# A change to a kernel

A Trainium2 kernel in raw Bass. Each change is traced through the code before it is run; then its result is given, and at the end why.

## The inputs

From the reference program:

~~~python
D_MODEL = 1024
BATCH = 1
SEQ = 512
DEPTH = 2
N_META = 16
N_A_LAYERS = DEPTH // 2
N_B_LAYERS = DEPTH - N_A_LAYERS
NORM_EPS = 1e-6
GDN_QK_HEADS = 8
GDN_V_HEADS = 16
GDN_DK = 128
GDN_DV = 128
GDN_CONV = 4
GDN_CHUNK = 64
GDN_QK_W = GDN_QK_HEADS * GDN_DK
GDN_V_W = GDN_V_HEADS * GDN_DV
GDN_CONV_W = 2 * GDN_QK_W + GDN_V_W
GDN_IN_W = GDN_CONV_W + GDN_V_W + 2 * GDN_V_HEADS
MLA_HEADS = 16
MLA_NOPE = 128
MLA_ROPE = 64
MLA_V = 128
MLA_Q_RANK = 256
MLA_KV_RANK = 128
MLA_QK = MLA_NOPE + MLA_ROPE
MLA_V_W = MLA_HEADS * MLA_V
MLA_IN_W = MLA_Q_RANK + MLA_V_W
ROPE_THETA = 10000.0
Q_BLOCK = 128
DEPTH_2 = 1
CTX_LEN = 256
GRID_W = 64
EPS = 1e-6
MIX_WIDTH = D_MODEL
GLA_WIDTH = MIX_WIDTH // 2
DIFF_WIDTH = MIX_WIDTH - GLA_WIDTH
GLA_HEADS = 4
GLA_DV = GLA_WIDTH // GLA_HEADS
GLA_DK = GLA_DV // 2
GLA_QK = GLA_HEADS * GLA_DK
GLA_GATE_RANK = 16
GLA_GATE_NORM = 16.0
GLA_CHUNK = 64
DIFF_HEADS = 4
DIFF_DV = DIFF_WIDTH // DIFF_HEADS
DIFF_DH = DIFF_DV // 2
def setup_inputs(seed=0):
    out = dict(first_inputs(seed))
    for name, value in second_inputs(seed + 1).items():
        if name != "x":
            out[name + "_2"] = value
    return out
def setup_inputs(seed=0):
    import zlib
    import numpy as np
    out = dict(_drawn_inputs(seed))
    spreads = {}
    factors = {'post_norm': 2.68,
     'gdn_out_norm': 2.867,
     'kv_norm': 4.585,
     'kv_latent_norm': 3.91,
     'mla_q_latent_norm': 8.0,
     'ctx_2': 2.813,
     'b_mod_2': 7.285,
     'norm1_g_2': 8.0,
     'gla_gate_up_2': 3.482,
     'gla_gate_bias_2': 8.0,
     'gla_norm_g_2': 8.0,
     'diff_q_norm_g_2': 8.0,
     'diff_k_norm_g_2': 8.0,
     'diff_lambda_q_2': 64.0,
     'diff_lambda_k_2': 8.0,
     'diff_norm_g_2': 64.0,
     'norm2_g_2': 8.0}
    for name, (base, spread) in spreads.items():
        noise = np.random.default_rng([zlib.crc32(name.encode()), seed]).standard_normal(out[name].shape)
        drawn = base * np.exp(spread * noise) if base else spread * noise
        out[name] = __import__('jax').numpy.asarray(drawn.astype(out[name].dtype))
    for name, factor in factors.items():
        out[name] = (out[name] * factor).astype(out[name].dtype)
    return out
~~~

## The kernel

This version passes the check below. Parts that the changes do not touch are left out, as marked.

~~~python
from contextlib import ExitStack
import concourse.bass as bass
import numpy as np
from concourse import mybir
F32 = mybir.dt.float32
ALU = mybir.AluOpType
ACT = mybir.ActivationFunctionType
AX = mybir.AxisListType
P = 128
D = 1024
KD = D // P
SEQ = 512
# ... lines 13 to 19 left out
QK_HEADS, V_HEADS = 8, 16
# ... lines 21 to 24 left out
MATS = 2 * NCH
# ... lines 26 to 117 left out
REUSED = {
# ... lines 119 to 121 left out
    "xm_d": ("silu", 32), "te": ("r_d", 8), "dnln": ("dt_d", 8),
# ... lines 123 to 125 left out
 "gde": ("invP", 48), "kdd_d": ("invT", 104), "snap_d": ("conv", 32),
# ... lines 127 to 130 left out
    "gsil": ("h_out", 16), "gfin": ("hn0", 8), "fs_d": ("mx", 64), "sqa_d": ("msq", 8), "gsum": ("vec_tr", 1), "fp_d": ("pn", 64), "fv_d": ("pt", 64), "ft_d": ("tr", 64),
# ... lines 132 to 145 left out
def two_blocks(nc, t):
    ctx = ExitStack()
    with ctx:
# ... lines 149 to 153 left out
        res = sb("res", KD * L)
# ... lines 155 to 208 left out
        pre = [scr[:, k * (L + 3):(k + 1) * (L + 3)] for k in range(2)]
# ... lines 210 to 215 left out
        R = [scr[:, a + k * 2 * L:a + (k + 1) * 2 * L] for k in range(8)]
# ... lines 217 to 222 left out
        Ub = [R[5][0:C], res[0:C, 2 * L:4 * L]]
# ... lines 224 to 226 left out
        T64 = res[0:64, 4 * L:4 * L + MATS * 64]
# ... lines 228 to 230 left out
        knat = scr[0:C, a + 18 * L:a + 18 * L + NCH * P]
        a += 18 * L + NCH * P
        oraw = scr[:, a:a + 2 * L]
        r2 = scr[:, a + 2 * L:a + 4 * L]
        assert a + 4 * L <= SCR_N
        vnat = big[0:C, V_HEADS * L:V_HEADS * L + 12 * P]
        modrow = big[:, V_HEADS * L + 12 * P + 512:V_HEADS * L + 12 * P + 512 + 6 * P]
        Sst = [hn_all[:, KD * L + 512 + k * 256:KD * L + 768 + k * 256] for k in range(2)]
        tbuf = hn_all[0:C, KD * L + 1024:KD * L + 1280]
        vkb = hn_all[0:C, KD * L + 1280:KD * L + 1536]
        hcb = [hn_all[0:C, KD * L + x:KD * L + x + 60].rearrange("p (k c h) -> p k c h", k=5, h=2) for x in (1536, 1620)]
        gl = hn_all[:, KD * L + 1600:KD * L + 1612]
        vnb = [big[0:C, V_HEADS * L + 1536 + k * 256:V_HEADS * L + 1792 + k * 256] for k in range(2)]
        def mat(ap, m):
            return ap[:, m * C:(m + 1) * C]
        ROWS = [slice(0, B32), slice(B32, 2 * B32), slice(2 * B32, C)]
        def blk(ap, m, r, q):
            return ap[r, m * C + q.start:m * C + q.stop]
        def blks(ap, r, q):
            return ap.rearrange("p (m n) -> p m n", m=MATS)[r, :, q]
        HAB = "ab"
        OUT_MEANS = ("ms0a", "ms0b", "ms1a", "ms1b")
        SCAN_SIDE = ("v1a", "v1b", "z0a", "z0b", "z1a", "z1b")
        EARLY = 12
        EARLY_ROWS = ("w0a", "w0b", "w1a", "w1b")
        LAST_SIDE = ("z1a", "z1b", "w1a", "w1b")
        def beside(i, l, part):
            nxt = i + 1 < QK_HEADS
            def q(name, a, b):
                if nxt:
                    return [(name, i + 1, a, b)]
                row = {"qa": ("w0a", 0), "qb": ("w0a", 6), "ka": ("w0b", 0), "kb": ("w0b", 6)}[name]
                return [(row[0], i, row[1] + 3 * a // 4, row[1] + 3 * b // 4)]
            v0 = lambda h, a, b: [("v0" + h, i + 1, a, b)] if nxt else [("z0" + h, i, a, b)]
            g = lambda name: [(name, i + 1, 0, 1)] if nxt else []
            own = lambda name: [(name, i, 0, 1)]
            out = lambda name: [(name, i - 1, 0, 1)] if i > 0 else []
            return {(1, 0): q("qa", 0, 4) + own("v0na"), (1, 1): q("qa", 4, 8) + own("m0") + own("v0nb"),
                    (2, 0): q("qb", 0, 4) + out("ms0a") + own("v1na"), (2, 1): q("qb", 4, 8) + out("ms0b") + own("v1nb"),
                    (3, 0): q("ka", 0, 4) + g("g0a") + own("m1") + out("ms1a"), (3, 1): q("ka", 4, 8) + g("g0b") + out("ms1b"),
                    (4, 0): q("kb", 0, 4) + g("g1a") + own("kna"), (4, 1): q("kb", 4, 8) + g("g1b") + own("knb"),
                    (5, 0): v0("a", 0, 4), (5, 1): v0("a", 4, 8), (6, 0): own("m2") + v0("b", 0, 4),
                    (6, 1): v0("b", 4, 8) + own("mt")}[l, part]
        def scan_side(i):
            if i + 1 == QK_HEADS:
# ... lines 276 to 282 stand in the diff
                for part_ in range(2):
                    SIDE += [(x, n_) for x, n_, _, b_ in beside(i_, l_, part_)
                             if b_ == (KD if x in DENSE else EARLY if x in EARLY_ROWS else 1)]
            SIDE += scan_side(i_)
        SIDE += [(x, QK_HEADS - 1) for x in OUT_MEANS]
        SIDES = len(SIDE)
        assert SIDES == GDN_SIDES
        NUMBER = {x: k + 1 for k, x in enumerate(SIDE)}
# ... lines 291 to 297 stand in the diff
                BANK[x_] = 5
            elif x_[0] == "mt":
                BANK[x_], small_ = 3, 1
            else:
                BANK[x_] = 3 + small_ % 3
                small_ += 1
        def side_no(name, n):
            return NUMBER[name, n]
        def side_bank(name, n):
            return BANK[name, n]
        def before(name, n):
            k = side_no(name, n) - 2
            while k >= 0 and BANK[SIDE[k]] != BANK[name, n]:
                k -= 1
            return SIDE[k] if k >= 0 else None
        def gate_no(name, n):
            return 5 * n + 2 * int(name[1]) + HAB.index(name[2]) + 1
        names = """const_in vec_in x_in vec_tr vec_ev x_tr x_ev c_act sq0_done ms0 rstd0 hn0 ba_mm ba_ev gate_gc
            s0 s1 s2 wm_in side_mm side_ev conv silu sq_d r_d gincl_d dperm dsc dtr dnsq
            dmin_d dt_d qk_d kk oss dnr lam_e nprep attn_d gscan invA invB invP invT ks_d t_d w_d vn_d vk_d ds_d
            st_d o_d oe_d sqo_d sso r2_d og_d act_chain dve_chain act_g dve_g go0 go1 go2 go3 gout
            gout_ev go_sq go_acc go_ms go_rstd gres mres act_chain2 dve_chain2 msq mms mrstd mhn md_in md_mm
            krt krf krr lat latsq lms lrs latn mh0 mh1 pj pev ex sc mx pn pt tr pv ogm zs act_chain3 dve_chain3
            cx_in ii0 ii1 ii2 ii3 small_in tab2_in dat doe osr glog_e gln gdx knat2_d gds gexp_in gexp gqk
            gpair gmask gattn mix_d wo_in0 wo_in1 wo_mm x1_d sq3_d ms3 rs3_d mt3_d xm2_d fi0 fi1 fi_mm hid_d
            sg_d fo0 fo1 fo_mm xo_d xo_tr ob_d out_st go_t csil_z rev rr km_d h_out h_in""".split()
        s = {n: sem(n) for n in names}
        s.update({n: s[old] for n, (old, _) in REUSED.items()})
        def up(name, n):
            return s[name], n + REUSED.get(name, (None, 0))[1] + (name in CREDITED)
        def credit(eng, names):
            for name in names:
                eng.sem_inc(s[name], 1)
        spill = nc.dram_tensor("h_spill", (P, KD * L), F32, kind="Internal").ap()
        w_gdn = t["gdn_w_in"][0].rearrange("(k p) n -> p k n", p=P)
        w_mod = t["w_mod_2"][0].rearrange("(k p) n -> p k n", p=P)
        def wslot(k, n, kt=KD):
            return slot[k][:, 0:kt * n].rearrange("p (k n) -> p k n", k=kt)
        act_link = dve_link = None
        block = ctx.enter_context(nc.Block())
        def gemm_out_load(sp, m):
            wv = t["gdn_w_out"][0].rearrange("(k p) n -> p k n", p=P)
            sp.dma_start(wslot(m % 4, P, 16), wv[:, :, m * P:(m + 1) * P]).then_inc(s["go%d" % (m % 4)], 16)
        def gemm_out_pe(pe, src, banks, early, late):
# ... lines 342 to 415 left out
                nc.vector.tensor_tensor(h[:, m, :], h[:, m, :], gtmp[:, m, 0:width], ALU.add).then_inc(s[n + "res"], 1)
# ... lines 417 to 465 left out
        PIECES = [(0, "z"), (0, "ka"), (0, "kb"), (0, "v0"), (0, "v1"), (0, "vm"), (0, "qn"), (0, "qr")]
        for h_ in range(1, MLA_HEADS):
            PIECES += [(h_, "z"), (h_, "qn"), (h_, "qr"), (h_, "ka"), (h_, "kb")]
# ... lines 469 to 474 left out
        def piece_bank(n):
# ... lines 476 to 478 left out
            return {"z": 7, "qn": 6, "qr": 7, "ka": 6, "kb": 7, "v0": 6, "v1": 7, "vm": 6}[kind]
# ... lines 480 to 522 left out
        def mla_pe(pe):
# ... lines 524 to 551 left out
            def piece(h, kind, part=None):
# ... lines 553 to 558 left out
                if last and part != 1:
                    if kind == "qn" and h >= 2:
                        pe.wait_ge(*up("ogm", h - 1))
                    elif PIECES[last - 1][1] == "qr":
# ... lines 563 to 572 left out
                elif kind in ("qn", "qr"):
# ... lines 574 to 576 left out
                elif kind in ("ka", "kb"):
                    x = slice(0, KEYS[1]) if kind == "ka" else slice(KEYS[1], L)
                    ins = mm(PS[:, b_, 0:x.stop - x.start], wkv_pair(p)[:, j, 0:P], ckv[:, x], start=True, stop=True)
                elif kind == "vm":
# ... lines 581 to 596 left out
            for kind in ("ka", "kb", "v0", "v1", "vm"):
# ... lines 598 to 602 left out
            def score(n, q):
# ... lines 604 to 606 left out
                elif n > 0:
# ... lines 608 to 638 left out
            for n in range(MLA_HEADS):
# ... lines 640 to 661 left out
                if nxt:
                    piece(n + 1, "qr")
                    piece(n + 1, "ka")
# ... lines 665 to 669 left out
                if nxt:
                    piece(n + 1, "kb")
# ... lines 672 to 708 left out
        def mla_act(act):
# ... lines 710 to 734 left out
            def piece(h, kind):
# ... lines 736 to 742 left out
                elif kind == "qn":
                    ins = A(qn_b[j], PS[:, b_, :], ACT.Copy)
                elif kind in ("ka", "kb"):
                    x = slice(0, KEYS[1]) if kind == "ka" else slice(KEYS[1], L)
                    ins = A(kn_b[j][:, x], PS[:, b_, 0:x.stop - x.start], ACT.Copy)
                elif kind == "vm":
# ... lines 749 to 770 left out
            for kind in ("z", "ka", "kb", "v0", "v1", "vm", "qn"):
                piece(0, kind)
            for n in range(MLA_HEADS):
# ... lines 774 to 785 left out
                if nxt:
                    piece(n + 1, "ka")
                turned(n, 0)
                if nxt:
                    piece(n + 1, "kb")
# ... lines 791 to 986 left out
        halves_ = [("tile", 31 + k_ // 2, 4 * (k_ % 2), 4 * (k_ % 2) + 4) for k_ in range(20)]
# ... lines 988 to 1007 left out
        for x_ in ORDER:
            if x_[0] == "tile" and x_[3] == KD:
                begun_ += 1
            if x_[0] == "merge_a":
                MERGE_BANK.append(2 + (begun_ + 1) % 2)
                MERGE_TE.append(begun_)
                MERGE_NEXT[begun_ + 1] = x_[1] + 1
# ... lines 1015 to 1017 left out
        for x_ in ORDER:
            PAIR_USES += {"lam": lambda x: [("lam", 0, "lam_d", 1)], "glog": lambda x: [("glog", x[1], "glog_e", x[1] + 1)],
# ... lines 1020 to 1025 left out
                      "perm": lambda x: [("perm", x[1], "drope", 2 * x[1] + 2)]}.get(x_[0], lambda x: [])(x_)
        masked_, copied_ = 1, 0
        for k_, x_ in enumerate(PAIR_USES):
            if x_[0] == "lv":
                if LV[x_[1]][1] < 5:
                    masked_ += 1
                    PAIR_USES[k_] = x_ + ("gmask", masked_)
                else:
                    copied_ += 1
                    PAIR_USES[k_] = x_ + ("gcopy", copied_)
        PAIR_AT = {x_[0:2]: k_ for k_, x_ in enumerate(PAIR_USES)}
# ... lines 1037 to 1102 left out
        def b2_pe(pe):
# ... lines 1104 to 1108 left out
            def tile(n, ka, kb):
# ... lines 1110 to 1112 left out
                if ka == 0:
# ... lines 1114 to 1120 left out
                for k in range(ka, kb):
# ... lines 1122 to 1126 left out
                    elif kind in ("gq", "gr", "dq"):
# ... lines 1128 to 1135 left out
                if kb == KD:
# ... lines 1137 to 1388 left out
        def b2_act(act):
# ... lines 1390 to 1406 left out
            def tile(n, ka, kb):
                if kb < KD:
# ... lines 1409 to 1416 left out
                elif kind == "gv":
                    ins = A(gv[:, m, idx * 256:(idx + 1) * 256], PS[:, b, 0:256], ACT.Copy)
                elif kind == "gq":
                    ins = A(gq[:, idx, :], PS[:, b, :], ACT.Copy, scale=0.125)
                elif kind == "gr":
# ... lines 1422 to 1424 left out
                elif kind == "dq":
# ... lines 1426 to 1849 left out
        def _(sp):
# ... lines 1851 to 1891 left out
            sp.dma_start(spill, res[:, :]).then_inc(s["h_out"], 16)
            used("kb", 0)
            qk_weights(1)
            used("v1b", 0)
            v_weights(1)
            for i in range(QK_HEADS):
# ... lines 1898 to 1901 left out
                if i + 2 < QK_HEADS:
                    used("kb", i + 1)
                    qk_weights(i + 2)
                if i + 1 < QK_HEADS:
                    used("m2", i)
                    mod_weights(i + 1, 0)
                if i + 2 < QK_HEADS:
                    used("v1b", i + 1)
                    v_weights(i + 2)
                if i + 2 == QK_HEADS:
                    used("kb", i + 1)
                    gemm_out_load(sp, 0)
                    used("v1b", i + 1)
                    gemm_out_load(sp, 1)
                if i + 1 < QK_HEADS:
                    used("z1b", i)
                    z_weights(i + 1)
            used("m2", QK_HEADS - 1)
            gemm_out_load(sp, 3)
            used("z1b", QK_HEADS - 1)
# ... lines 1922 to 1925 left out
            sp.wait_ge(*up("h_out", 16))
# ... lines 1927 to 1931 left out
        def _(pe):
# ... lines 1933 to 1958 left out
            for k in range(KD):
                pe.wait_ge(*up("hn0", k + 1))
# ... lines 1961 to 1971 left out
            def gate_sums():
                pe.wait_ge(*up("ba_ev", 1))
                mm(PS[0:C, 0, 0:96], const("incl", C), GV[:, K_G * 96:K_G * 96 + 96], start=True, stop=True)
                mm(PS[0:C, 1, 0:96], ones[0:C, 0:C], GV[:, K_G * 96:K_G * 96 + 96], start=True, stop=True)\
                    .then_inc(s["gate_gc"], 1)
# ... lines 1977 to 2003 left out
            def natural(name, n):
                b = begin(name, n)
                if name[0] == "v":
                    pe.wait_ge(*up("silu", 4 * n + 3 + int(name[1])))
# ... lines 2008 to 2066 left out
            def item(name, n, ka=0, kb=KD):
                if name in EARLY_ROWS:
                    early_rows(name, n, range(ka, kb))
                elif name[0] == "g":
                    gates(name, n)
                elif name == "mt":
                    mod_columns(name, n)
                elif name[0:2] == "ms":
                    out_mean(name, n)
                elif name[0] == "m":
                    modulate(name, n)
                elif name in DENSE:
                    dense(name, n, range(ka, kb))
                else:
                    natural(name, n)
            def invert(i):
                U = Ub[i % 2]
# ... lines 2084 to 2086 left out
                T64_ = T64.rearrange("p (m n) -> p m n", m=MATS)
                P6_ = P6.rearrange("p (m n) -> p m n", m=MATS)
                for l in range(1, LEVELS):
# ... lines 2090 to 2094 left out
                    for name, n, ka, kb in beside(i, l, 0):
                        item(name, n, ka, kb)
# ... lines 2097 to 2106 left out
                    for name, n, ka, kb in beside(i, l, 1):
                        item(name, n, ka, kb)
# ... lines 2109 to 2113 left out
                for name, n, ka, kb in beside(i, 5, 0):
                    item(name, n, ka, kb)
                pe.wait_ge(*up("side_ev", side_no("knb", i)))
                pe.wait_ge(*up("dmin_d", 5 * min(i + 2, QK_HEADS) - 1))
# ... lines 2118 to 2124 left out
                for name, n, ka, kb in beside(i, 5, 1):
                    item(name, n, ka, kb)
# ... lines 2127 to 2131 left out
                for name, n, ka, kb in beside(i, 6, 0):
                    item(name, n, ka, kb)
# ... lines 2134 to 2137 left out
                for name, n, ka, kb in beside(i, 6, 1):
                    item(name, n, ka, kb)
            def scan(i):
                n = i + 1
                qk_, U = qkb[i % 2], Ub[i % 2]
                todo = [(x, k) for x in scan_side(i) for k in range(EARLY if x[0] in EARLY_ROWS else KD)]
                def fill(j):
                    for (name, of), k in todo[len(todo) * j // 24:len(todo) * (j + 1) // 24]:
                        (early_rows if name in EARLY_ROWS else dense)(name, of, range(k, k + 1))
                pe.wait_ge(*up("invT", i * 13 + 13))
                pe.wait_ge(*up("side_ev", side_no("knb", i)))
                pe.wait_ge(*up("attn_d", i + 1))
                for c in range(NCH):
                    x = slice(c * C, (c + 1) * C)
                    if c > 0:
                        pe.wait_ge(*up("st_d", i * 5 + c))
                        mm(PS[0:C, 0, 0:256], qk_[:, 1, x], Sst[c % 2], start=True, stop=True).then_inc(s["ks_d"], 1)
                    fill(4 * c)
                    if c > 0:
                        pe.wait_ge(*up("t_d", i * 5 + c))
                    for h in range(2):
                        rhs = tbuf[:, h * P:(h + 1) * P] if c > 0 else vnat[:, h * 6 * P:h * 6 * P + P]
                        ins = mm(PS[0:C, 0, 256 + h * P:256 + (h + 1) * P], mat(U, 6 * h + c), rhs, start=True,
                                 stop=True)
                    ins.then_inc(s["w_d"], 1)
                    fill(4 * c + 1)
                    if n < QK_HEADS:
                        if c == 0:
                            squares(0, n)
                    if c < NCH - 1:
                        pe.wait_ge(*up("vk_d", i * 5 + c + 1))
                        mm(PS[:, 1, 0:256], knat[:, c * P:(c + 1) * P], vkb, start=True, stop=True)\
                            .then_inc(s["ds_d"], 1)
                    fill(4 * c + 2)
                    pe.wait_ge(*up("vn_d", i * 6 + c + 1))
                    if c == 1:
                        pe.wait_ge(*up("side_ev", side_no("mt", i)))
                    if c >= 2:
                        pe.wait_ge(*up("oe_d", i * 6 + c - 1))
                    for h in range(2):
                        o = PS[:, 2 + c % 2, h * C:(h + 1) * C]
                        if c > 0:
                            mm(o, Sst[c % 2][:, h * P:(h + 1) * P], egb[:, h, x], start=True, stop=False)
                        ins = mm(o, vnb[c % 2][:, h * P:(h + 1) * P], mat(AT, 6 * h + c), start=(c == 0), stop=True)
                    ins.then_inc(s["o_d"], 1)
                    fill(4 * c + 3)
                    if n < QK_HEADS:
                        if c == 0:
# ... lines 2186 to 2203 stand in the diff
                scan(i)
            for name in OUT_MEANS:
                item(name, QK_HEADS - 1)
            pe.wait_ge(*up("oe_d", 6 * QK_HEADS))
            gemm_out_pe(pe, og, HALVES, up("og_d", QK_HEADS - 1), up("og_d", QK_HEADS))
            mla_pe(pe)
            b2_pe(pe)
        @block.scalar
        def _(act):
            nonlocal act_link
            chain = Chain(act, s["act_chain"])
            act_link = chain.link
            credit(act, ["ob_d"])
            A = nc.scalar.activation
            act.wait_ge(*up("x_tr", 1))
            A(hT[:, :, 0:N_META], PS[:, 1, 0:KD * N_META].rearrange("p (k n) -> p k n", k=KD), ACT.Copy)\
                .then_inc(s["x_ev"], 1)
            for n in range(4):
                b = 2 + 2 * (n % 2)
                act.wait_ge(*up("x_tr", n + 2))
                A(hT[:, :, N_META + n * P:N_META + (n + 1) * P],
                  PS[:, b:b + 2, :].rearrange("p b (k n) -> p (b k) n", n=P), ACT.Copy).then_inc(s["x_ev"], 1)
            act.wait_ge(*up("x_ev", 5))
            for k in range(KD):
                A(sq0[:, k, :], hT[:, k, :], ACT.Square).then_inc(s["sq0_done"], 1)
            act.wait_ge(*up("vec_tr", 1))
            A(vecs[:, 0:2 * P + 4], PS[:, 0, 0:2 * P + 4], ACT.Copy).then_inc(s["vec_ev"], 1)
            act.wait_ge(*up("ms0", 1))
            act_link(A(two(rstd0), halves(6), ACT.Ln, bias=eps))
            A(rstd0, rstd0, ACT.Exp, scale=-0.5).then_inc(s["rstd0"], 1)
            ba = PS[0:C, 0, 0:192].rearrange("p (c n) -> p c n", n=32)
            gx = [ga[:, 96 * k:96 * k + 96] for k in range(8)]
            g3 = [x.rearrange("p (c h) -> p c h", h=V_HEADS) for x in gx]
            act.wait_ge(*up("vec_in", 16 * 24))
            A(nega, alog, ACT.Exp).then_inc(s["act_g"], 1)
            act.wait_ge(*up("vec_ev", 1))
            for n, name in enumerate(("c", "cctx")):
                act.wait_ge(*up("csil_z", 1))
                A(csil[:, n::32], cols(name), ACT.Silu).then_inc(s["c_act"], 1)
            act.wait_ge(*up("ba_mm", 1))
            A(two(bap), PS[:, 4:6, 0:HALF], ACT.Copy).then_inc(s["act_g"], 1)
            def gates_a():
                act.wait_ge(*up("ba_mm", 2))
                A(g3[0], ba[:, :, 0:16], ACT.Exp, scale=-1.0).then_inc(s["act_g"], 1)
            def gates_b():
                act.wait_ge(*up("dve_g", 1))
                act_link(A(gx[3], gx[2], ACT.Exp))
                A(gx[3], gx[3], ACT.Ln, bias=one[0:C]).then_inc(s["act_g"], 1)
            def gates_c():
                act.wait_ge(*up("gate_gc", 1))
                A(GV[:, 0:96], PS[0:C, 0, 0:96], ACT.Copy).then_inc(s["act_g"], 1)
                A(gx[4], PS[0:C, 0, 0:96], ACT.Exp).then_inc(s["act_g"], 1)
                act.wait_ge(*up("dve_g", 2))
                A(gx[5], gx[5], ACT.Exp).then_inc(s["act_g"], 1)
# ... lines 2258 to 2262 left out
            def raw(name, n):
                c = ("q", "k", "v0", "v1").index(name[:-1])
                b = half(name)
                src = ready(name, n)
                if n > 0 or c >= 2:
                    act.wait_ge(*up("conv", n * 4 + c - 1))
                    act.wait_ge(*up("silu", n * 4 + c - 1))
                tile = (n, n + 8, n * 2 + 16, n * 2 + 17)[c]
                A(acc[c % 2][:, b * HALF:(b + 1) * HALF], src, ACT.Copy, scale=CONV[:, 3, tile:tile + 1])
                A(pre[c % 2][:, 3 + b * HALF:3 + (b + 1) * HALF], src, ACT.Copy).then_inc(s["side_ev"], 1)
            def silu(c, n):
                act.wait_ge(*up("conv", n * 4 + c + 1))
                A(act6[:, c, :], acc[c % 2], ACT.Silu).then_inc(s["silu"], 1)
            def square(n):
                act.wait_ge(*up("silu", n * 4 + 2))
# ... lines 2278 to 2286 left out
            def decay(name, n):
                src = ready(name, n)
                if n > 0:
                    act.wait_ge(*up("attn_d", n))
                b = half(name)
                A(egbn[:, int(name[1]), b * HALF:(b + 1) * HALF], src, ACT.Exp).then_inc(s["side_ev"], 1)
            def pair_decay(n):
                act.wait_ge(*up("dmin_d", n * 5 + 5))
                A(DT, DT, ACT.Exp).then_inc(s["dt_d"], 1)
            def norm_log(w, n):
                act.wait_ge(*up("rr", 2 * n + w + 1))
                A(two(lrn[:, w * L:(w + 1) * L]), halves(4), ACT.Ln, bias=(eps128, eps)[w], scale=(float(P), 1.0)[w])\
                    .then_inc(s["rev"], 1)
# ... lines 2300 to 2302 left out
            def early_part(name, n):
                src = ready(name, n)
                act.wait_ge(*up("conv", 4 * QK_HEADS))
                act.wait_ge(*up("silu", 4 * QK_HEADS))
# ... lines 2307 to 2335 left out
            def invert(i):
                n = i + 1
                nxt = n < QK_HEADS
# ... lines 2339 to 2343 left out
                if nxt:
                    raw("qa", n)
# ... lines 2346 to 2349 left out
                if nxt:
                    raw("qb", n)
# ... lines 2352 to 2355 left out
                if nxt:
                    decay("g0a", n)
                mod_row("m1", i)
                means("ms1a")
                if nxt:
                    raw("ka", n)
                    decay("g0b", n)
# ... lines 2363 to 2365 left out
                if nxt:
                    decay("g1a", n)
                natural("kna", i)
                if nxt:
                    raw("kb", n)
                    decay("g1b", n)
                else:
                    early_part("w0b", i)
                natural("knb", i)
                if nxt:
                    pair_decay(n)
                    silu(0, n)
                    silu(1, n)
                    square(n)
                    raw("v0a", n)
                else:
                    zgate("z0a", i)
                mod_row("m2", i)
                if nxt:
                    raw("v0b", n)
                else:
                    zgate("z0b", i)
                mod_cols(i)
            def scan(i):
                n = i + 1
                if n < QK_HEADS:
                    norm_log(0, n)
                    if i == 0:
                        act.wait_ge(*up("h_out", 16))
                    output(0, i)
                    norm_log(1, n)
                    norm_exp(n)
                    raw("v1a", n)
                    output(1, i)
                    raw("v1b", n)
                    output(2, i)
                    silu(2, n)
                    zgate("z0a", i)
                    output(3, i)
                    zgate("z0b", i)
                    output(4, i)
                    silu(3, n)
                    zgate("z1a", i)
                    output(5, i)
                    zgate("z1b", i)
                else:
                    for c in range(NCH):
                        output(c, i)
                        if c in (1, 2):
                            zgate({1: "z1a", 2: "z1b"}[c], i)
# ... lines 2416 to 2444 stand in the diff
                scan(i)
            for name in OUT_MEANS:
                out_log(name, QK_HEADS - 1)
            out_rstd(QK_HEADS - 1)
            gemm_out_act(act, "g", yT, two, halves)
            mla_act(act)
            b2_act(act)
        @block.vector
        def _(dve):
            nonlocal dve_link
            chain = Chain(dve, s["dve_chain"])
            dve_link = chain.link
            credit(dve, ["og_d", "hid_d", "xo_d"])
            V = nc.vector
            V.memset(csil[:, :], 0.0).then_inc(s["csil_z"], 1)
            dve.wait_ge(*up("const_in", 16))
            dve.wait_ge(*up("vec_ev", 1))
            dve.wait_ge(*up("rstd0", 1))
# ... lines 2463 to 2468 stand in the diff
            dve.wait_ge(*up("act_g", 3))
            dve_link(V.tensor_tensor(g3[1], ba[:, :, 16:32], dtb.rearrange("p (o h) -> p o h", o=1)
                                     .broadcast_to([C, NCH, 16]), ALU.add))
            dve_link(V.tensor_scalar(gx[2], gx[1], -1.0, None, ALU.mult))
            V.tensor_tensor(gx[2], gx[2], gx[1], ALU.min).then_inc(s["dve_g"], 1)
            dve.wait_ge(*up("act_g", 4))
            dve_link(V.tensor_scalar(gx[0], gx[0], 1.0, None, ALU.add))
            dve_link(V.reciprocal(GV[:, K_BETA * 96:K_BETA * 96 + 96], gx[0]))
            dve_link(V.scalar_tensor_tensor(out=gx[1], in0=gx[1], scalar=0.0, in1=gx[3], op0=ALU.max, op1=ALU.add))
            dve_link(V.tensor_scalar(gx[1], gx[1], -1.0, None, ALU.mult))
            V.tensor_tensor(GVk[:, K_G], g3[1], nega.rearrange("p (o h) -> p o h", o=1).broadcast_to([C, NCH, 16]),
                            ALU.mult).then_inc(s["ba_ev"], 1)
            dve.wait_ge(*up("act_g", 6))
            V.tensor_scalar(GV[:, K_EGN * 96:K_EGN * 96 + 96], gx[4], -1.0, None, ALU.mult)
            V.tensor_tensor(gx[5], PS[0:C, 1, 0:96], GV[:, 0:96], ALU.subtract).then_inc(s["dve_g"], 1)
# ... lines 2484 to 2492 stand in the diff
                for j in steps:
                    ins = V.scalar_tensor_tensor(out=acc[c % 2], in0=pre[c % 2][:, j:j + L], scalar=CONV[:, j, tile:tile + 1],
                                                 in1=acc[c % 2], op0=ALU.mult, op1=ALU.add)
                    if j < 2:
                        dve_link(ins)
                    else:
                        ins.then_inc(s["conv"], 1)
            def b3(ap, n=2):
                return ap.rearrange("p (b c n) -> p b c n", b=n, n=C)
            h2 = lambda ap: ap.rearrange("p (h n) -> p h n", h=2)
            rep = lambda ap: ap.rearrange("p (o n) -> p o n", o=1).broadcast_to([C, 2, L])
            def chunk_gates(n):
                hc = hcb[n % 2]
                dve_link(V.tensor_copy(hc[:, :, :, :], GVk[:, :, :, 2 * n:2 * n + 2]))
                V.tensor_tensor(gincl.rearrange("p (h c n) -> p h c n", h=2, n=C),
                                const("incl", C).rearrange("p (a b n) -> p a b n", a=1, b=1).broadcast_to([C, 2, NCH, C]),
                                hc[:, K_G].rearrange("p c (h o) -> p h c o", o=1).broadcast_to([C, 2, NCH, C]),
                                ALU.mult).then_inc(s["gincl_d"], 1)
            def exponent(name, n):
                h, b = int(name[1]), HAB.index(name[2])
                dve.wait_ge(*up("side_ev", side_no(name, n)))
                at = h * L + b * HALF
                V.tensor_tensor(DT[:, at:at + HALF].rearrange("p (c n) -> p c n", n=C),
                                PS[0:C, side_bank(name, n), 0:HALF].rearrange("p (c n) -> p c n", n=C),
                                hcb[n % 2][:, K_GC, HC * b:HC * b + HC, h:h + 1].broadcast_to([C, HC, C]), ALU.subtract)\
                    .then_inc(s["dmin_d"], 1)
            def bounded(n):
                dve.wait_ge(*up("dmin_d", n * 5 + 4))
                V.tensor_scalar(DT, DT, 0.0, None, ALU.min).then_inc(s["dmin_d"], 1)
            def normalise(n):
                dve.wait_ge(*up("r_d", n + 1))
                V.tensor_tensor(qkb[n % 2], act6[:, 0:2, :], h2(lrn), ALU.mult).then_inc(s["qk_d"], 1)
            def pair_mask(w, n):
                dve.wait_ge(*up("kk", 2 * n + w + 1))
                V.tensor_tensor(b3((kkm, kqm)[w]), PS[0:C, 4:6, 0:HALF].rearrange("p b (c n) -> p b c n", n=C),
                                const(("strict", "incl")[w], C).rearrange("p (a b n) -> p a b n", a=1, b=1)
                                .broadcast_to([C, 2, HC, C]), ALU.mult).then_inc(s["km_d"], 1)
            def pair_matrix(n):
                dve.wait_ge(*up("dt_d", n + 1))
                dve.wait_ge(*up("km_d", 2 * n + 1))
                dve_link(V.tensor_tensor(h2(NT), h2(DT), rep(kkm), ALU.mult))
                n4 = NT.rearrange("p (h c n) -> p h c n", h=2, n=C)
                V.tensor_tensor(n4, n4, hcb[n % 2][:, K_BETA].rearrange("p c (h o) -> p h c o", o=1)
                                .broadcast_to([C, 2, NCH, C]), ALU.mult).then_inc(s["nprep"], 1)
            ident32 = const("ident32", C).rearrange("p (o n) -> p o n", o=1).broadcast_to([C, MATS, B32])
            c12 = lambda ap: ap.rearrange("p (m n) -> p m n", n=B32)
            def start_inverse(n):
# ... lines 2540 to 2545 left out
                dve_link(ins)
                dve_link(V.tensor_tensor(c12(TUc[:, 1]), ident32, c12(TUc[:, 1]), ALU.subtract))
# ... lines 2548 to 2554 left out
            def output_decays(n, h):
                if h == 0:
                    dve_link(V.tensor_copy(gl, egbn.rearrange("p h (c n) -> p (h c) n", n=C)[:, :, C - 1]))
# ... lines 2558 to 2561 left out
            def out_scale(n):
                dve.wait_ge(*up("r2_d", n + 1))
                dve_link(V.scalar_tensor_tensor(out=oraw, in0=oraw, scalar=col("gdnout"), in1=r2, op0=ALU.mult,
# ... lines 2565 to 2568 left out
            def invert(i):
                n = i + 1
                nxt = n < QK_HEADS
                U = Ub[i % 2]
                for l in range(1, LEVELS):
# ... lines 2574 to 2576 left out
                    if l == 2 and nxt:
                        dve.wait_ge(*up("attn_d", i + 1))
                        chunk_gates(n)
                    if l == 3 and nxt:
                        exponent("g0a", n)
                        convolve(0, n, (0,))
                    if l == 4 and nxt:
                        convolve(0, n, (2,))
                        exponent("g1a", n)
# ... lines 2586 to 2591 left out
                    if l == 3 and nxt:
                        exponent("g0b", n)
                        convolve(0, n, (1,))
                a, b, c = ROWS
                def diagonal(w, r):
                    k = r.stop - r.start
                    o = T64.rearrange("p (m n) -> p m n", m=MATS)[r, :, r] if w == 0 else blks(U, r, r)
# ... lines 2599 to 2604 left out
                if nxt:
                    exponent("g1b", n)
                dve.wait_ge(*up("invB", i * 6 + 5))
                V.tensor_copy(T64.rearrange("p (m n) -> p m n", m=MATS)[b, :, a], c12(PS[b, 3, 0:MATS * B32]))\
                    .then_inc(s["invT"], 1)
                V.tensor_copy(blks(U, a, b), c12(PS[a, 4, 0:MATS * B32])).then_inc(s["invT"], 1)
                if nxt:
                    bounded(n)
                    convolve(1, n)
# ... lines 2614 to 2620 left out
                V.tensor_copy(blks(U, slice(0, 64), c), PS[0:64, 2, 0:MATS * 24].rearrange("p (m n) -> p m n", m=MATS))\
                    .then_inc(s["invT"], 1)
            def scan(i):
                n = i + 1
                nxt = n < QK_HEADS
                hc = hcb[i % 2]
                for c in range(NCH):
                    if c > 0:
                        dve.wait_ge(*up("ks_d", i * 5 + c))
                        for h in range(2):
                            ins = V.scalar_tensor_tensor(out=tbuf[:, h * P:(h + 1) * P], in0=PS[0:C, 0, h * P:(h + 1) * P],
                                                         scalar=hc[:, K_EGN, c, h:h + 1],
                                                         in1=vnat[:, (6 * h + c) * P:(6 * h + c + 1) * P],
                                                         op0=ALU.mult, op1=ALU.add)
                        ins.then_inc(s["t_d"], 1)
                    dve.wait_ge(*up("w_d", i * 6 + c + 1))
                    for o, kind, done in ((vkb, K_KD, "vk_d"), (vnb[c % 2], K_BETA, "vn_d")):
                        if kind == K_KD and c == NCH - 1:
                            continue
                        V.tensor_tensor(h2(o), h2(PS[0:C, 0, 256:512]),
                                        hc[:, kind, c, :].rearrange("p (h o) -> p h o", o=1).broadcast_to([C, 2, P]),
                                        ALU.mult).then_inc(s[done], 1)
                    if c < NCH - 1:
                        dve.wait_ge(*up("ds_d", i * 5 + c + 1))
                        if c == 0:
                            ins = V.tensor_copy(Sst[1], PS[:, 1, 0:256])
                        else:
                            dve.wait_ge(*up("st_d", i * 5 + c))
                            for h in range(2):
                                x = slice(h * P, (h + 1) * P)
                                ins = V.scalar_tensor_tensor(out=Sst[(c + 1) % 2][:, x], in0=Sst[c % 2][:, x],
                                                             scalar=gl[:, 6 * h + c:6 * h + c + 1], in1=PS[:, 1, x],
                                                             op0=ALU.mult, op1=ALU.add)
                        ins.then_inc(s["st_d"], 1)
                    if nxt:
                        if c == 1:
                            normalise(n)
                        if c == 2:
                            convolve(2, n)
                        if c == 3:
                            pair_mask(0, n)
                            convolve(3, n)
                        if c == 4:
                            pair_mask(1, n)
# ... lines 2665 to 2689 stand in the diff
            out_scale(QK_HEADS - 1)
            out_gate(QK_HEADS - 1)
            gemm_out_dve(dve, "g", "post0", yT, hT, L)
            mla_dve(dve)
            b2_dve(dve)
INPUTS = ["x", "meta_tokens", "pre_norm", "post_norm", "gdn_w_in", "gdn_conv_w", "gdn_a_log", "gdn_dt_bias",
          "gdn_out_norm", "gdn_w_out", "kv_norm", "kv_w_down", "kv_latent_norm", "kv_w_up", "mla_w_in",
          "mla_q_latent_norm", "mla_w_q_up", "mla_w_out", "c_2", "ctx_2", "c_ctx_2", "w_mod_2", "b_mod_2",
          "norm1_g_2", "w_in_2", "gla_gate_up_2", "gla_gate_bias_2", "gla_norm_g_2", "diff_q_norm_g_2",
          "diff_k_norm_g_2", "diff_lambda_q_2", "diff_lambda_k_2", "diff_norm_g_2", "w_out_2", "norm2_g_2",
          "w_ffn_in_2", "w_ffn_out_2"]
def kernel(**inputs):
    import numpy as _np
    import concourse.bacc as _bacc
    from concourse.bass_utils import run_bass_kernel_spmd as _run
    nc = _bacc.Bacc("TRN2", target_bir_lowering=False, num_devices=1)
    arrays = {name: _np.ascontiguousarray(inputs[name]) for name in INPUTS}
    arrays["tables"] = _tables()
    arrays["tables2"] = _tables2()
    t = {name: nc.dram_tensor("in_" + name, a.shape, F32, kind="ExternalInput").ap() for name, a in arrays.items()}
    t["out"] = nc.dram_tensor("out_0", (1, SEQ, D), F32, kind="ExternalOutput").ap()
    two_blocks(nc, t)
    r = _run(nc, [{"in_" + name: a for name, a in arrays.items()}], core_ids=[0])
    return r.results[0]["out_0"]
~~~

## The check

Each version is built for the chip and then run in the instruction-level simulator with its race detector on. The run must end, and the outputs must be finite and agree with the reference within bounds. A version can fail by a data race, a semaphore race, a deadlock, NaN or inf, wrong values, a read of memory that it has not written, or a refusal by the build. The simulator fills memory that was never written with NaN and refuses most reads of bytes that still belong to an earlier tile. The race detector takes semaphore waits and drains, with what follows from them, as order. Queue order serves between TensorE's matmuls and transposes, except in the row-tile case below; on another engine it does not order a compute instruction's write after an earlier compute instruction's read, whatever the distance. It also counts as data races, when nothing orders them, two engines on one PSUM bank and 32-partition quadrant, reads included; two matmuls from different row tiles of one tiling mode into one bank and quadrant; and two Pool instructions in which different Q7 cores both read or both write the same 16 partitions, the cores being counted from each operand's start partition. A wait on an engine's compute instruction covers its earlier compute instructions. Most reads of SBUF or PSUM bytes last written under another tensor's name are refused, padding included.

## Change 1, to the kernel above

~~~diff
--- before.py
+++ after.py
@@ -276,7 +276,7 @@
                 return [(x, i) for x in LAST_SIDE]
             return [(x, i if x[0] == "z" else i + 1) for x in SCAN_SIDE]
         DENSE = tuple(x + y for x in ("q", "k", "v0", "v1", "z0", "z1") for y in HAB)
-        SIDE = [(x, 0) for x in ("qa", "qb", "ka", "kb", "v0a", "g0a", "g0b", "v0b", "g1a", "g1b", "v1a", "v1b")]
+        SIDE = [(x, 0) for x in ("qa", "qb", "ka", "g0a", "g0b", "g1a", "g1b", "kb", "v0a", "v0b", "v1a", "v1b")]
         SMALL0 = len(SIDE)
         for i_ in range(QK_HEADS):
             for l_ in range(1, 7):
@@ -291,7 +291,9 @@
         BANK = {}
         dense_, small_ = 0, 0
         for k_, x_ in enumerate(SIDE):
-            if k_ < SMALL0 or x_[0] in DENSE + EARLY_ROWS or x_[0] in OUT_MEANS and x_[1] == QK_HEADS - 1:
+            if k_ < SMALL0 and x_[0][0] == "g":
+                BANK[x_] = {"g0a": 2, "g0b": 3, "g1a": 0, "g1b": 1}[x_[0]]
+            elif k_ < SMALL0 or x_[0] in DENSE + EARLY_ROWS or x_[0] in OUT_MEANS and x_[1] == QK_HEADS - 1:
                 BANK[x_] = 6 + dense_ % 2
                 dense_ += 1
             elif x_[0] == "m2":
@@ -2186,18 +2188,22 @@
                             squares(1, n)
                         if c in (2, 3):
                             products(c - 2, n)
-            item("qa", 0)
+            item("qa", 0, 0, 2)
             gate_rows()
-            for name in ("qb", "ka"):
+            item("qa", 0, 2, KD)
+            item("qb", 0, 0, 6)
+            gate_sums()
+            item("qb", 0, 6, KD)
+            for name in ("ka", "g0a", "g0b", "g1a", "g1b", "kb", "v0a"):
                 item(name, 0)
-            gate_sums()
-            for name in ("kb", "v0a", "g0a", "g0b", "v0b", "g1a", "g1b"):
-                item(name, 0)
+            item("v0b", 0, 0, 4)
             squares(0, 0)
+            item("v0b", 0, 4, KD)
             squares(1, 0)
             item("v1a", 0)
-            item("v1b", 0)
+            item("v1b", 0, 0, 2)
             products(0, 0)
+            item("v1b", 0, 2, KD)
             products(1, 0)
             for i in range(QK_HEADS):
                 invert(i)
@@ -2416,29 +2422,27 @@
                         if c >= 4:
                             early_part({4: "w1a", 5: "w1b"}[c], i)
             act.wait_ge(*up("x_ev", 5))
+            gates_a()
+            gates_b()
             raw("qa", 0)
-            gates_a()
+            gates_c()
             raw("qb", 0)
-            gates_b()
             raw("ka", 0)
+            for name in ("g0a", "g0b", "g1a", "g1b"):
+                decay(name, 0)
+            pair_decay(0)
             raw("kb", 0)
-            gates_c()
             silu(0, 0)
-            raw("v0a", 0)
-            decay("g0a", 0)
-            decay("g0b", 0)
             silu(1, 0)
             square(0)
+            raw("v0a", 0)
+            norm_log(0, 0)
             raw("v0b", 0)
-            decay("g1a", 0)
-            decay("g1b", 0)
-            norm_log(0, 0)
             norm_log(1, 0)
             norm_exp(0)
             raw("v1a", 0)
+            silu(2, 0)
             raw("v1b", 0)
-            pair_decay(0)
-            silu(2, 0)
             silu(3, 0)
             for i in range(QK_HEADS):
                 invert(i)
@@ -2463,6 +2467,12 @@
             for k in range(KD):
                 V.scalar_tensor_tensor(out=hn[:, k, :], in0=hT[:, k, :], scalar=col("pre0", k), in1=rstd0,
                                        op0=ALU.mult, op1=ALU.mult).then_inc(s["hn0"], 1)
+            dve.wait_ge(*up("h_out", 16))
+            V.memset(T64, 0.0)
+            V.memset(Ub[1], 0.0)
+            for k in range(2):
+                ins = V.memset(pre[k][:, 0:3], 0.0)
+            dve_link(ins)
             ba = PS[0:C, 0, 0:192].rearrange("p (c n) -> p c n", n=32)
             gx = [ga[:, 96 * k:96 * k + 96] for k in range(8)]
             g3 = [x.rearrange("p (c h) -> p c h", h=V_HEADS) for x in gx]
@@ -2484,9 +2494,6 @@
             dve.wait_ge(*up("act_g", 7))
             dve_link(V.tensor_tensor(GV[:, K_KD * 96:K_KD * 96 + 96], gx[5], GV[:, K_BETA * 96:K_BETA * 96 + 96],
                                      ALU.mult))
-            for k in range(2):
-                ins = V.memset(pre[k][:, 0:3], 0.0)
-            dve_link(ins)
             def convolve(c, n, steps=range(3)):
                 tile = (n, n + 8, n * 2 + 16, n * 2 + 17)[c]
                 dve.wait_ge(*up("side_ev", side_no(("qb", "kb", "v0b", "v1b")[c], n)))
@@ -2665,25 +2672,22 @@
                             pair_matrix(n)
                 if nxt:
                     start_inverse(n)
+            chunk_gates(0)
+            convolve(0, 0)
+            for name in ("g0a", "g0b", "g1a", "g1b"):
+                exponent(name, 0)
+            bounded(0)
+            convolve(1, 0)
             V.memset(Ub[0], 0.0)
             V.memset(Tw, 0.0)
             V.memset(Uw, 0.0)
-            chunk_gates(0)
-            convolve(0, 0)
-            convolve(1, 0)
-            for name in ("g0a", "g0b", "g1a", "g1b"):
-                exponent(name, 0)
-            bounded(0)
+            convolve(2, 0)
             normalise(0)
-            convolve(2, 0)
             pair_mask(0, 0)
-            pair_mask(1, 0)
             pair_matrix(0)
             start_inverse(0)
+            pair_mask(1, 0)
             convolve(3, 0)
-            dve.wait_ge(*up("h_out", 16))
-            V.memset(T64, 0.0)
-            V.memset(Ub[1], 0.0)
             for i in range(QK_HEADS):
                 invert(i)
                 scan(i)
~~~

### Trace

1. Hunks in diff order.
 - SIDE: head 0's order becomes qa qb ka g0a g0b g1a g1b kb v0a v0b v1a v1b.
 - BANK: head 0's gates move to PSUM banks 2, 3, 0, 1.
 - PE: prologue items are split around `gate_rows`, `gate_sums`, `squares` and `products`.
 - ACT: gates_a and gates_b precede raw qa; decays and `pair_decay(0)` come earlier; silu and norm calls are reordered.
 - DVE: the `h_out` wait and the memsets of T64, Ub[1] and `pre` move directly behind the hn0 loop.
 - DVE: the old `pre` memsets go.
 - DVE: the prologue is reordered; `pair_mask(1, 0)` now follows `start_inverse(0)`; the old `h_out` block goes.

2. SIDE numbering. It must match the order of `side_mm` and `side_ev` on both engines. PE issues qa, qb, ka, g0a, g0b, g1a, g1b, kb, v0a, v0b, v1a, v1b. ACT evacuates in exactly that order, with silu and norm calls between. The length stays 12, so `SIDES == GDN_SIDES` is unaffected.

3. Bank parity. Head 0's dense items took banks 6 and 7 alternately among 12 entries; now eight do: qa 6, qb 7, ka 6, kb 7, v0a 6, v0b 7, v1a 6, v1b 7. Both 12 and 8 are even, so later dense items keep their banks. `small_` still starts at 0 for the later items.

4. Do g1a in bank 0 and g1b in bank 1 collide with the gate sums? `gate_sums` writes both banks; ACT reads bank 0 in `gates_c`, and DVE reads bank 1 in `V.tensor_tensor(gx[5], PS[0:C, 1, 0:96], ...)`. `chunk_gates(0)` increments `gincl_d` after DVE has waited for `act_g` 7 and issued chained work. The gate product consumes `gincl`; its wait is in the omitted body of `gates`. With that wait, both bank reads are finished. For the readers of the new banks, `exponent` waits for `side_ev` of the same name, so DVE reads after ACT's decay.

5. Deadlock in the gate chain? PE does two k-steps of qa, then `gate_rows`. ACT's gates_a waits for `ba_mm` 2, gates_b for `dve_g` 1, which DVE gives after `act_g` 3. `act_g` 4 leads to `ba_ev`, which releases `gate_sums` after six k-steps of qb. Neither qa nor qb needs an ACT evacuation of an earlier prologue side. `gates_c` then gets `gate_gc`, and DVE gives `dve_g` 2 after `act_g` 6. The chain advances.

6. Deadlock later? `pair_decay(0)` waits for `dmin_d` 5: four exponents and `bounded(0)`. DVE's `convolve(0,0)` before them needs only qb. `silu(1,0)` needs `convolve(1,0)`, which needs kb, evacuated just before. `raw("v0a",0)` needs conv 1 and silu 1. `norm_log(0,0)` needs `squares(0,0)`, issued after four k-steps of v0b; v0b does not depend on that log. `silu(2,0)` needs conv 3, which precedes `normalise(0)`. `pair_mask(1,0)` needs `products(1,0)`, which follows the first mask. No cycle appears.

7. The moved memsets. Is the storage free? `T64 = res[0:64, 4 * L:4 * L + MATS * 64]` and `Ub[1] = res[0:C, 2 * L:4 * L]`. L is 528 and MATS is 12, so Ub[1] covers columns 1056 to 2111 and T64 covers 2112 to 2879. The residual is spilled from `res[:, :]`; the omitted declaration of hT is not visible, but the KD·L spill of h and the later use of hT as the residual point to hT lying in `res`. Then Ub[1] is hT rows k = 2 and 3, and T64 is k = 4 and part of 5.

8. Readers of those rows before the memset. ACT's squares of hT are covered: DVE waited for `rstd0`, whose mean consumes sq0. The spill DMA is covered by `h_out` 16. The remaining readers are DVE's own `V.scalar_tensor_tensor(out=hn[:, k, :], in0=hT[:, k, :], ...)` for k = 0 to 7.

9. What stands between those reads and the write? The hn0 loop only increments `hn0`; it uses no `dve_link`. Then come `dve.wait_ge(*up("h_out", 16))` and `V.memset(T64, 0.0)`. For k = 2 to 5 the memsets overwrite what was just read, with at most two to six instructions between. Queue order on VectorE does not serve for a write after a read under the check. The Trainium skill's VectorE page likewise says its per-op DRAIN is a start gap and no visibility fence. The trailing `dve_link(ins)` comes after the T64 and Ub[1] writes.

10. Could `h_out` imply hn0? Only if SP waited, before the spill, for something downstream of hn0; SP lines 1851 to 1891 are left out. The spill itself needs just the evacuated hT, and the printed `used` waits follow it. Before the change, `act_g` waits and many `dve_link` calls lay between reads and memsets, giving order through later DVE instructions. Those no longer precede the writes.

11. `pre` memsets: they lie in `scr`, columns 0:3 of each buffer, while `raw` writes from column 3. `dve_link(ins)` still precedes the convolutions. Whether an earlier tenant of `scr` is live depends on omitted declarations.

12. `pair_mask(1,0)` after `start_inverse(0)`: PE may begin `invert(0)` while DVE still reads banks 4 and 5. The first small sides are v0na in bank 3, m0 in bank 4, v0nb in bank 5; `before` finds no earlier side in banks 4 or 5. A level-1 wait for a DVE evacuation between the parts would cover this, but lines 2097 to 2106 are left out. The PSUM page counts any engine pair on one bank and quadrant as a collision, so this is a second, weaker exposure.

13. Weighing: bank parity, semaphore order and progress hold. The foremost risk is the unlinked DVE memset over hT rows that DVE has just read; only an unseen SP wait could order it. The bank 4 and 5 exposure is of the same class. The forecast is a data race.

Verdict before the run: it fails with a data race (chance of passing: 37 in 100).

### Result

The version failed with a data race.

~~~text
RaceCondition: Single-core race (core 0)
WRITE(res) without proper synchronization with prior op READ(res) which is DVE instruction #6, but this WRITE is only synchronized with DVE instructions through #0.
Prior Instruction I-13140 : DVE TensorScalarPtr out=[dt.float32@hn_all_set+2112:[[6144, 128], [1, 528]]] in=[dt.float32@res_set+2112:[[4224, 128], [1, 528]], dt.float32@vecs_set+132:[[384, 128], [1, 1]], dt.float32@scr_set+12288:[[19880, 128], [1, 528]]] op0=AluOpType.mult reverse0=False op1=AluOpType.mult reverse1=False apply_transpose=False is_tensor_scalar_addr=False is_scalar_tensor_tensor=True is_tensor_tensor_scan=False negate_second_output=False  update:S[hn0]++1
Current Instruction I-13145 : DVE Memset wait:S[h_out]>=16 out=[dt.float32@res_set+2112:[[4224, 64], [1, 768]]] mode=Const constant=0 
~~~

## Trying a fix

Steps 9 and 13 found this fault: I-13140 is the hn0 loop's k = 4 read of `res` at column 2112 and I-13145 is `V.memset(T64, 0.0)`. The wait for `h_out` 16 orders DVE only through #0, so a wait for all eight `hn0` increments is needed; it covers `Ub[1]` too.

~~~diff
--- before.py
+++ after.py
@@ -2469,4 +2469,5 @@
                                        op0=ALU.mult, op1=ALU.mult).then_inc(s["hn0"], 1)
             dve.wait_ge(*up("h_out", 16))
+            dve.wait_ge(*up("hn0", KD))
             V.memset(T64, 0.0)
             V.memset(Ub[1], 0.0)
~~~

Each of the eight hn0 instructions increments `hn0`, and PE already waits for counts up to 8, so the new wait is reachable and orders every hT read before both memsets. It sits behind the increments it counts, so it adds no cycle. What remains is the delayed `pair_mask(1, 0)` against PE's use of banks 4 and 5, likely covered by a left-out level-1 wait, and earlier tenants of the `pre` columns. Passing is more likely than not. Chance of passing: 77 in 100.

The patched version passed the check.

The patched version passed (it was not run on a chip). The patch cures the fault with slightly more order than needed. "a wait for all eight `hn0` increments is needed" is false: the memsets touch only rows k = 2 to 5, so `up("hn0", 6)` would cover them. That a left-out level-1 wait covers `pair_mask(1, 0)` remains a guess.

## Why change 1 failed

The rule comes from the check: queue order on VectorE does not order a write after an earlier read, whatever the distance. In the kernel before the change, many `dve_link` calls and waits on ACT and PE stood between the reads of hT and the memsets. On a chip harm is unlikely (not run): the Trainium skill calls the VectorE queue strict FIFO, two or more whole instructions lie between, and its measured stale cases are reads after writes.

The trace in hindsight. The verdict before the run was right. Step 9 decided it, on the overlap found in step 7, and both hold.

Step 7 inferred from left-out declarations that hT lies in `res`; the message confirms it. Step 10 left open an SP wait that would carry `hn0` into `h_out`; the message settles that there is none. Steps 4, 11 and 12 rested partly on left-out lines. The patched version keeps the moved `pair_mask(1, 0)`, the gate banks and the early `pre` memsets and passes, so the check finds no fault there.

To carry over. When a memset of aliased storage moves up behind a loop on the same VectorE queue, check which of that loop's instructions read the same columns, and whether a wait or a drain that covers their completion, and not only another reader's, precedes the write. A wait on their own semaphore serves, and so does a wait on a later VectorE instruction or on something that follows from one.
